# A change to a kernel

A Trainium2 kernel in raw Bass. Each change is traced through the code before it is run; then its result is given, and at the end why.

## The inputs

From the reference program:

~~~python
D_MODEL = 1024
BATCH = 1
SEQ = 1024
DEPTH = 1
DEC_BATCH = 8
DEC_SEQ = 16
PAST_LEN = 256
CHUNK = 64
MIX_WIDTH = D_MODEL
M_HEADS = 4
R_HEADS = 4
M_WIDTH = MIX_WIDTH // 2
R_WIDTH = MIX_WIDTH - M_WIDTH
M_DH = M_WIDTH // M_HEADS
R_DH = R_WIDTH // R_HEADS
IN_WIDTH = 4 * M_WIDTH + 2 * M_HEADS + 4 * R_WIDTH
I_OFF = 4 * M_WIDTH
F_OFF = I_OFF + M_HEADS
ROPE_BASE = 10000.0
PEER_HEADS = 8
PEER_NKEYS = 128
PEER_NEXP = PEER_NKEYS * PEER_NKEYS
PEER_DQ = 256
PEER_TOPK = 16
PEER_BLOCK = 128
LN_EPS = 1e-5
HEAD_EPS = 1e-6
ALPHA = (2.0 * DEPTH) ** 0.25
BETA = (8.0 * DEPTH) ** -0.25
kernel_name = "hymba_mlstm_retention_peer_stream_step"
F32 = jnp.float32
_drawn_inputs = setup_inputs
def setup_inputs(seed: int = 0) -> dict:
    key = jax.random.key(seed)
    ks = jax.random.split(key, 24)
    nrm = lambda k, shp, s: jax.random.normal(k, shp, F32) * s
    D = D_MODEL
    b_in = nrm(ks[10], (DEPTH, IN_WIDTH), 0.02)
    b_in = b_in.at[:, F_OFF:F_OFF + M_HEADS].add(jnp.linspace(3.0, 6.0, M_HEADS))
    w_in = nrm(ks[9], (DEPTH, D, IN_WIDTH), D ** -0.5)
    vcols = jnp.zeros((IN_WIDTH,), F32).at[2 * M_WIDTH:3 * M_WIDTH].set(1.0)
    vcols = vcols.at[F_OFF + M_HEADS + 2 * R_WIDTH:F_OFF + M_HEADS + 3 * R_WIDTH].set(1.0)
    w_in = w_in * (1.0 + (BETA - 1.0) * vcols)
    return {
        "x_prompt": nrm(ks[0], (BATCH, SEQ, D), 1.0),
        "x_sample": nrm(ks[1], (DEC_BATCH, DEC_SEQ, D), 1.0),
        "c_prompt": nrm(ks[2], (BATCH, D), 1.0),
        "c_sample": nrm(ks[3], (DEC_BATCH, D), 1.0),
        "state_mlstm_C": nrm(ks[4], (DEPTH, DEC_BATCH, M_HEADS, M_DH, M_DH), 0.1),
        "state_mlstm_n": nrm(ks[5], (DEPTH, DEC_BATCH, M_HEADS, M_DH), 0.5),
        "state_mlstm_m": nrm(ks[6], (DEPTH, DEC_BATCH, M_HEADS), 0.5),
        "state_ret_S": nrm(ks[7], (DEPTH, DEC_BATCH, R_HEADS, R_DH, R_DH), 0.1),
        "w_ada": nrm(ks[8], (DEPTH, D, 6 * D), D ** -0.5),
        "b_ada": nrm(ks[11], (DEPTH, 6 * D), 0.02),
        "w_in": w_in,
        "b_in": b_in,
        "head_g": 1.0 + nrm(ks[12], (DEPTH, MIX_WIDTH), 0.02),
        "w_out": nrm(ks[13], (DEPTH, MIX_WIDTH, D), BETA * MIX_WIDTH ** -0.5),
        "ln1_g": 1.0 + nrm(ks[14], (DEPTH, D), 0.02),
        "ln1_b": nrm(ks[15], (DEPTH, D), 0.02),
        "w_pq": nrm(ks[16], (DEPTH, D, PEER_HEADS * PEER_DQ), D ** -0.5),
        "sub_keys": nrm(ks[17], (DEPTH, 2, PEER_NKEYS, PEER_DQ // 2), (PEER_DQ // 2) ** -0.5),
        "expert_u": nrm(ks[18], (DEPTH, PEER_NEXP, D), D ** -0.5),
        "expert_v": nrm(ks[19], (DEPTH, PEER_NEXP, D), BETA * PEER_HEADS ** -0.5),
        "ln2_g": 1.0 + nrm(ks[20], (DEPTH, D), 0.02),
        "ln2_b": nrm(ks[21], (DEPTH, D), 0.02),
    }
def setup_inputs(seed=0):
    import zlib
    import numpy as np
    out = dict(_drawn_inputs(seed))
    spreads = {}
    factors = {'head_g': 63.976, 'ln2_g': 24.513, 'ln2_b': 23.392}
    for name, (base, spread) in spreads.items():
        noise = np.random.default_rng([zlib.crc32(name.encode()), seed]).standard_normal(out[name].shape)
        drawn = base * np.exp(spread * noise) if base else spread * noise
        out[name] = __import__('jax').numpy.asarray(drawn.astype(out[name].dtype))
    for name, factor in factors.items():
        out[name] = (out[name] * factor).astype(out[name].dtype)
    return out
~~~

## The kernel

This version passes the check below. Parts that the changes do not touch are left out, as marked.

~~~python
from contextlib import ExitStack
import concourse.bass as bass
from concourse import mybir
F32 = mybir.dt.float32
U32 = mybir.dt.uint32
F32R = mybir.dt.float32r
ALU = mybir.AluOpType
ACT = mybir.ActivationFunctionType
AX = mybir.AxisListType.X
P = 128
D = 1024
KC = D // P
SEQ, SEQS, SLEN = 1024, 8, 16
NP = SEQ // P
NB = NP + 1
SB = NB - 1
# ... lines 17 to 20 left out
MW = H * DH
# ... lines 22 to 26 left out
LN_EPS = 1e-5
HEAD_EPS = 1e-6
# ... lines 29 to 32 left out
NK = 128
# ... lines 34 to 38 left out
ND = 5
# ... lines 40 to 75 left out
    c["iota"] = np.tile(np.arange(NK)[None], (128, 1))
    diff = (t[None, :] - t[:, None]).astype(np.float64)
    dr = [np.where(low.T, np.exp(lg[h] * np.maximum(diff, 0)), 0) for h in range(H)]
    ds = [np.where(lows.T, np.exp(lg[h] * np.maximum(diff, 0)), 0) for h in range(H)]
# ... lines 80 to 86 left out
class Order:
    def __init__(self, eng, sem):
        self.eng, self.sem, self.n = eng, sem, 0
    def link(self, ins):
        self.n += 1
        ins.then_inc(self.sem, 1)
        self.eng.wait_ge(self.sem, self.n)
    def restart(self):
        self.eng.sem_clear(self.sem)
        self.n = 0
def alone(eng):
    eng.sem_inc(TICK[eng.engine], 1)
TICK = {}
def build(nc, a, o):
    with ExitStack() as top:
        def sem(name):
            return top.enter_context(nc.semaphore(name))
        def dram(name, shape):
            return nc.dram_tensor(name, shape, F32).ap()
        for eng in (nc.scalar, nc.vector, nc.gpsimd):
# ... lines 107 to 109 left out
        x1_d = dram("x1_d", [NTOK, D])
        h2_d = dram("h2_d", [NTOK, D])
# ... lines 112 to 118 left out
            hB = mid.enter_context(nc.sbuf_tensor("hB", [P, NB, D], F32))
            gB = mid.enter_context(nc.sbuf_tensor("gB", [P, NB, D], F32))
# ... lines 121 to 123 left out
        with ExitStack() as late:
            def keep(name, shape, dt=F32):
                return late.enter_context(nc.sbuf_tensor(name, shape, dt))
            experts, gates = keep("experts", [P, NG + 1, SLOTS], U32), keep("gates", [P, NG, SLOTS])
            with nc.sbuf_tensor("h2T", [P, KC, TD + P], F32) as h2T:
# ... lines 129 to 137 left out
    cols = slice(part * D, (part + 1) * D)
# ... lines 139 to 144 left out
def modulation_phase(nc, a, sem, mod_d, g2_d, cst, ones, const):
    WCOL = 512
    NCB = 6 * D // WCOL
    NBUF = 3
    ident = const("ident")
    with ExitStack() as ctx:
        def sb(name, shape):
            return ctx.enter_context(nc.sbuf_tensor(name, shape, F32))
# ... lines 153 to 158 left out
        cps = ctx.enter_context(nc.psum_tensor("cps", [P, KC, 9], F32))
        mps = ctx.enter_context(nc.psum_tensor("mod_ps", [9, 2, WCOL], F32))
# ... lines 161 to 222 left out
def mixer_phase(nc, a, o, sem, mod_d, cst, ones, const, hB, gB):
    _, _, C_p, n_p, m_p, S_p, C_s, n_s, m_s, S_s = o
    ident = const("ident")
    with ExitStack() as ctx:
        def sb(name, shape):
            return ctx.enter_context(nc.sbuf_tensor(name, shape, F32))
# ... lines 229 to 236 left out
        G = {n: sb("g_" + n, [P, NB, H]) for n in
# ... lines 238 to 248 left out
        with ExitStack() as c2:
            def sb2(name, shape):
                return c2.enter_context(nc.sbuf_tensor(name, shape, F32))
            NX = 2
# ... lines 253 to 292 left out
                def stats(b):
                    dve.wait_ge(x_in[b % NX], 16 * (b // NX + 1))
                    for i in range(2):
                        ins = dve.bn_stats(st[:, b % 2, i, :], xb[:, b % NX, i * 512:(i + 1) * 512])
                    own.link(ins)
                    own.link(dve.bn_aggr(mv[:, b % 2, :], st[:, b % 2, :, :]))
                    dve.tensor_scalar(mv[:, b % 2, 1:2], mv[:, b % 2, 1:2], LN_EPS, None, ALU.add).then_inc(var_ready, 1)
# ... lines 300 to 430 left out
        with ExitStack() as c2:
            def sb2(name, shape):
                return c2.enter_context(nc.sbuf_tensor(name, shape, F32))
# ... lines 434 to 470 left out
            def rounds(eng, body):
                for grp in range(2):
                    with eng.Fori(0, H // 2) as i:
                        body(grp, i)
# ... lines 475 to 482 left out
                def body(grp, i):
                    for hh in range(2):
                        head = 4 * grp + 2 * i + hh
                        h = 2 * i + hh
                        sp.wait_ge(z_done, NB * (head + 1))
                        sp.wait_ge(z_taken, NB * (head + 1))
                        for dst, src in weights(hh, grp, h):
                            sp.dma_start(dst, src).then_inc(w_in_[hh], 16)
                        sp.wait_ge(state_free[hh], 2 * grp + i + 1)
                        src = a["state_ret_S"] if grp else a["state_mlstm_C"]
                        sp.dma_start(Cs[:, hh, :, 0:DH],
                                     src[0, :, bass.ds(h, 1), :, :].rearrange("b h d e -> d (b h) e")
                                     ).then_inc(cs_in[hh], 16)
                        if not grp:
                            sp.dma_start(Cs[:, hh, :, DH:VW],
                                     a["state_mlstm_n"][0, :, bass.ds(h, 1), :].rearrange("b h d -> d (b h)").unsqueeze(2),
                                     allow_slow_non_contiguous=True).then_inc(cs_in[hh], 16)
# ... lines 500 to 510 left out
                def body(grp, i):
                    for hh in range(2):
                        n = 36 * grp + 18 * i + NB * hh
                        h = 2 * i + hh
                        oc, on, ocs, ons = (S_p, n_p, S_s, n_s) if grp else (C_p, n_p, C_s, n_s)
                        pool.wait_ge(c_ready, n + NP + 1)
                        alone(pool)
                        pool.dma_start(oc[0, 0, bass.ds(h, 1), :, :].rearrange("h d e -> d (h e)"), C[:, hh, 0:DH]
                                       ).then_inc(stored[hh], 16)
                        if not grp:
                            pool.dma_start(n_p[0, 0, bass.ds(h, 1), :].rearrange("h d -> d h"), C[:, hh, DH:VW],
                                           allow_slow_non_contiguous=True).then_inc(stored[hh], 16)
                        pool.wait_ge(c_ready, n + NB + 1)
                        alone(pool)
                        pool.dma_start(ocs[0, :, bass.ds(h, 1), :, :].rearrange("b h d e -> d (b h) e"),
                                       Cs[:, hh, :, 0:DH]).then_inc(stored[hh], 16)
                        if not grp:
                            pool.dma_start(n_s[0, :, bass.ds(h, 1), :].rearrange("b h d -> d (b h)").unsqueeze(2),
                                           Cs[:, hh, :, DH:VW], allow_slow_non_contiguous=True).then_inc(stored[hh], 16)
                        pool.wait_ge(stored[hh], stores_before(grp, i + 1))
                        pool.sem_inc(state_free[hh], 1)
# ... lines 532 to 585 left out
                def body(grp, i):
                    project(grp, i, 0)
                    for j in range(STEPS):
                        if j + 1 < STEPS:
                            project(grp, i, j + 1)
                        small(grp, i, j)
                rounds(pe, body)
            @block.scalar
            def _(act):
                act.wait_ge(zeroed, 3)
                def body(grp, i):
                    for j in range(STEPS):
# ... lines 598 to 607 left out
                        if not grp:
                            act.wait_ge(mrow_done, n + 1)
                            alone(act)
                            act.activation(dm[:, :], m_ps[:, 0, :], ACT.Exp,
                                           bias=G["a"][:, b, bass.ds(2 * i + hh, 1)]).then_inc(dm_ready, 1)
# ... lines 613 to 617 left out
                        scale = (const("interR", H * (b == SB), H)[:, bass.ds(2 * i + hh, 1)] if grp
                                 else G["inter"][:, b, bass.ds(2 * i + hh, 1)])
                        act.activation(xo[:, 0:vw], xo_ps[:, 0:vw], ACT.Copy, scale=scale).then_inc(inter_ready, 1)
                rounds(act, body)
            @block.vector
            def _(dve):
                own = Order(dve, order)
                dve.wait_ge(zeroed, 3)
                def step(grp, i, j):
# ... lines 627 to 635 left out
                    dve.tensor_tensor(zc[:, pb, 0:4 * DH].rearrange("p (c d) -> p c d", c=4), zps[pb][:, :, :],
                                      bh[:, hh, :, :], ALU.add).then_inc(z_taken, 1)
                    dve.wait_ge(z_taken, n + 1 + ZP)
                    k = zc[:, pb, DH:2 * DH]
                    if grp:
# ... lines 641 to 649 left out
                        dve.tensor_tensor(r[:, :, 1, :], r[:, :, 1, :], rt[:, :, 1, :], ALU.add).then_inc(z_ready, 1)
                        dve.wait_ge(z_ready, n - 36 + 1)
# ... lines 652 to 681 left out
                    if not sample:
                        dve.scalar_tensor_tensor(C[:, hh, 0:vw], C[:, hh, 0:vw], dec, kv_ps[:, 0:vw], ALU.mult, ALU.add
                                                 ).then_inc(c_ready, 1)
                    else:
                        dve.wait_ge(cs_in[hh], states_in(grp, i))
                        for bank, (lo, hi) in zip((kv_ps[:, :], flat(m_ps), flat(s_ps)), CHUNKS):
                            for s in range(lo, hi):
                                dc = const("decR", H, H)[:, bass.ds(h, 1)] if grp else decS[:, s, bass.ds(h, 1)]
                                ins = dve.scalar_tensor_tensor(Cs[:, hh, s, 0:vw], Cs[:, hh, s, 0:vw], dc,
                                                               bank[:, (s - lo) * vw:(s - lo + 1) * vw], ALU.mult, ALU.add)
                        ins.then_inc(c_ready, 1)
                def body(grp, i):
                    own.restart()
                    for j in range(STEPS):
                        step(grp, i, j)
                rounds(dve, body)
def output_phase(nc, a, sem, mod_d, x1_d, h2_d, const, hB, gB):
    ident = const("ident")
    NH = 2 * H
    with ExitStack() as ctx:
        def sb(name, shape):
            return ctx.enter_context(nc.sbuf_tensor(name, shape, F32))
        wo = sb("wo", [P, KC, D])
        hg, l1g, l1b = sb("hg", [P, D]), sb("l1g", [P, D]), sb("l1b", [P, D])
# ... lines 706 to 734 stand in the diff
                    for dst, part in ((g1, 2), (sc2, 4), (sh2, 3)):
# ... lines 736 to 761 stand in the diff
                pe.wait_ge(y_ready, b + 1)
                for k in range(KC):
                    mm = pe.transpose(tps[k // 4][:, k % 4, :], y[:, k * P:(k + 1) * P], ident)
                mm.then_inc(yT_ps, 1)
# ... lines 766 to 826 stand in the diff
def routing_phase(nc, a, sem, h2_d, weight_d, const, h2T, experts, gates):
    ident, iota = const("ident"), const("iota")
    QUADS = P // 4
    with ExitStack() as ctx:
        def sb(name, shape, dt=F32):
            return ctx.enter_context(nc.sbuf_tensor(name, shape, dt))
        wq = sb("wq", [P, KC, HC * P])
        keysT = sb("keysT", [P, 2, P])
        h2 = sb("r_h2", [P, D])
        qT = sb("r_qT", [P, HC, P])
        S, S2 = sb("r_S", [P, HC, NK]), sb("r_S2", [P, HC, NK])
        cand = S[:, :, :].rearrange("p a b -> p (a b)").rearrange("p (h n) -> p h n", n=2 * NK)
# ... lines 839 to 842 left out
        pickT = sb("pickT", [P, 3, P])
        partf = part[:, :, :].bitcast(F32)
        gate, zsum = pick[:, 2, :].rearrange("p (h k) -> p h k", h=PH), sb("zsum", [P, PH])
        hotI, hotJ = sb("hotI", [P, 2, 4, NK]), sb("hotJ", [P, 2, 4, NK])
        HP = P // 2
        stage = sb("stage", [P, 2, NK, HP])
        keys = stage[:, 0, 0:4, :].rearrange("p (c a) b -> p c (a b)", c=2)
        qps = [ctx.enter_context(nc.psum_tensor(f"q4{i}", [P, 4, P], F32)) for i in range(2)]
        sps = ctx.enter_context(nc.psum_tensor("s4", [P, HC, NK], F32))
        wps = [ctx.enter_context(nc.psum_tensor(f"w4{i}", [P, 4, NK], F32)) for i in range(2)]
        w_in_, kT_ps, kT_done = sem("r_w"), sem("r_kTp"), sem("r_kT")
        blk_in, h2T_ps, h2T_done, q_ps, q_done, s_ps, s_done, s_free = (
            sem("r_in"), sem("r_h2Tp"), sem("r_h2T"), sem("r_qp"), sem("r_q"), sem("r_sp"), sem("r_s"), sem("r_sf"))
        tv_ready, gexp, pick_ready, pickT_ps, pickT_done = (
            sem("r_tv"), sem("r_gexp"), sem("r_pick"), sem("r_pTp"), sem("r_pT"))
        hotI_ready, hotJ_ready, w_ps, w_done, w_stored, order = (
            sem("r_hi"), sem("r_hj"), sem("r_wp"), sem("r_wd"),
            [sem("r_ws0"), sem("r_ws1")], sem("r_dve"))
        block = ctx.enter_context(nc.Block())
        def rounds(eng, body):
# ... lines 863 to 872 stand in the diff
        @block.sync
        def _(sp):
# ... lines 875 to 884 stand in the diff
                        sp.dma_start(weight_d[:, :, bass.ds((b - 1) * P + half * HP, HP)].rearrange("i j t -> j i t"),
                                     stage[:, half, :, :]).then_inc(w_stored[half], 16)
            rounds(sp, body)
            for half in range(2):
                sp.wait_ge(w_stored[half], 16 * ND)
        @block.tensor
        def _(pe):
            def front(b, slot, q):
                if q == 0:
                    pe.wait_ge(blk_in, 16 * b + 16)
                if q < 2:
                    for k in range(4):
                        at = (4 * q + k) * P
                        mm = pe.transpose(qps[q][:, k, :], h2[:, at:at + P], ident)
                    if q == 1:
                        mm.then_inc(h2T_ps, 1)
                hc = q - Q0
                if 0 <= hc < HC:
# ... lines 903 to 906 left out
                    for k in range(KC):
                        mm = pe.matmul(qps[hc // 4 % 2][:, hc % 4, :], wq[:, k, hc * P:(hc + 1) * P],
                                       h2T[:, k, bass.ds(slot * P, P)], start=(k == 0), stop=(k == KC - 1))
                    if hc % 4 == 3:
                        mm.then_inc(q_ps, 1)
                g = q - S0
                if 0 <= g < 4:
# ... lines 914 to 916 left out
                    for hc in range(4 * g, 4 * g + 4):
                        mm = pe.matmul(sps[:, hc, :], qT[:, hc, :], keysT[:, hc % 2, :], start=True, stop=True)
                    if g == 3:
                        mm.then_inc(s_ps, 1)
            pe.wait_ge(w_in_, 32)
            for c in range(2):
                mm = pe.transpose(qps[0][:, c, :], keys[:, c, :], ident)
            mm.then_inc(kT_ps, 1)
# ... lines 925 to 927 left out
            def body(b, slot, dense, table):
                for q in range(QUADS):
                    if table:
                        n = QUADS * (b - 1) + q
                        pe.wait_ge(hotJ_ready, n + 1)
                        pe.wait_ge(hotI_ready, n + 1)
                        if q >= 2:
                            pe.wait_ge(w_done, n - 1)
                        for t in range(4):
                            mm = pe.matmul(wps[q % 2][:, t, :], hotJ[:, q % 2, t, :], hotI[:, q % 2, t, :],
                                           start=True, stop=True)
                        mm.then_inc(w_ps, 1)
                    if slot is not None:
                        front(b + 1, slot, q)
                if dense:
                    pe.wait_ge(pick_ready, b + 1)
                    for c in range(3):
                        mm = pe.transpose(qps[0][:, c, :], pick[:, c, :], ident)
                    mm.then_inc(pickT_ps, 1)
                    pe.wait_ge(pickT_done, b + 1)
                    pe.wait_ge(w_done, QUADS * b)
            rounds(pe, body)
        @block.scalar
        def _(act):
            def front(b, slot, q):
                if q == 1:
                    act.wait_ge(h2T_ps, b + 1)
# ... lines 955 to 975 left out
            def body(b, slot, dense, table):
                for q in range(QUADS):
                    if q == EXP0:
                        act.wait_ge(tv_ready, b + 1)
                        act.activation(gate, gate, ACT.Exp).then_inc(gexp, 1)
                    if table:
                        if q % (QUADS // 2) == 0:
                            act.wait_ge(w_stored[q // (QUADS // 2)], 16 * (b - 1))
                            alone(act)
                        act.wait_ge(w_ps, QUADS * (b - 1) + q + 1)
                        at = 4 * q % HP
                        act.activation(stage[:, 4 * q // HP, :, at:at + 4].rearrange("j i t -> j t i"),
                                       wps[q % 2][:, :, :], ACT.Copy).then_inc(w_done, 1)
                    if slot is not None:
                        front(b + 1, slot, q)
                if slot is not None:
                    scores(b + 1)
                if dense:
                    act.wait_ge(pickT_ps, b + 1)
                    act.activation(pickT[:, :, :], qps[0][:, 0:3, :], ACT.Copy).then_inc(pickT_done, 1)
            rounds(act, body)
        @block.gpsimd
        def _(pool):
            with pool.Fori(0, ND) as b:
                pool.wait_ge(pickT_done, b + 1)
                alone(pool)
                for q in range(QUADS):
# ... lines 1003 to 1012 stand in the diff
            def top16(values, indices, data, spare, groups, between):
                for q in range(groups):
                    ins = dve.max(values[:, q, 0:8], data[:, q, :])
                own.link(ins)
                between(2)
                for q in range(groups):
                    dve.max_index(indices[:, q, 0:8], values[:, q, 0:8], data[:, q, :])
                    ins = dve.match_replace(spare[:, q, :], values[:, q, 0:8], data[:, q, :], LOWEST)
                    if q % 4 == 3 and q < groups - 1:
                        between(2)
                own.link(ins)
                between(2)
                for q in range(groups):
                    ins = dve.max(values[:, q, 8:16], spare[:, q, :])
                own.link(ins)
                between(2)
                for q in range(groups):
                    ins = dve.max_index(indices[:, q, 8:16], values[:, q, 8:16], spare[:, q, :])
                own.link(ins)
            def body(b, slot, dense, table):
                own.restart()
                quads = iter(range(QUADS))
                def hot(count):
                    for q in range(QUADS):
                        if not table or count == 0:
                            return
                        q = next(quads, None)
                        if q is None:
                            return
                        count -= 1
                        if q == 0:
# ... lines 1044 to 1054 stand in the diff
                top16(sv, si, S, S2, HC, hot)
                hot(1)
                dve.tensor_copy(sif[:, :, :], si[:, :, :])
                v = sv[:, :, :].rearrange("p (h c) k -> p h c k", c=2)
                f = sif[:, :, :].rearrange("p (h c) k -> p h c k", c=2)
                shape = [P, PH, TOPK, TOPK]
                own.link(dve.tensor_tensor(cand[:, :, :].rearrange("p h (i j) -> p h i j", i=TOPK),
                                           v[:, :, 0, :].unsqueeze(3).broadcast_to(shape),
                                           v[:, :, 1, :].unsqueeze(2).broadcast_to(shape), ALU.add))
                spare = S2[:, :, :].rearrange("p a b -> p (a b)").rearrange("p (h n) -> p h n", n=256)
                top16(tv, ti, cand, spare, PH, hot)
                dve.tensor_tensor(gate, tv[:, :, :], tv[:, :, 0:1].broadcast_to([P, PH, TOPK]),
                                  ALU.subtract).then_inc(tv_ready, 1)
# ... lines 1068 to 1074 left out
                for c in range(2):
                    pc = partf[:, c, :].rearrange("p (h k) -> p h k", h=PH).unsqueeze(3).broadcast_to(shape)
                    io = const("iota16").unsqueeze(1).unsqueeze(1).broadcast_to(shape)
                    ins = dve.tensor_tensor(eqs[c], pc, io, ALU.is_equal)
                    hot(1)
                own.link(ins)
                for c in range(2):
                    ins = dve.tensor_tensor(eqs[c], eqs[c], f[:, :, c, :].unsqueeze(2).broadcast_to(shape), ALU.mult)
                    hot(1)
                own.link(ins)
                for c in range(2):
                    ins = dve.tensor_reduce(pick[:, c, :].rearrange("p (h k) -> p h k", h=PH), eqs[c], AX, ALU.add)
# ... lines 1087 to 1105 left out
def expert_phase(nc, a, sem, h2_d, weight_d, const, h2T, h2T_parts, experts, gates, acc):
    ident = const("ident")
    GS = 4
    RS = NK // NG
# ... lines 1110 to 1112 left out
    NU = len(UNITS)
    VB = 4
    HT = TD // 2
    with ExitStack() as ctx:
        def sb(name, shape, dt=F32):
            return ctx.enter_context(nc.sbuf_tensor(name, shape, dt))
# ... lines 1119 to 1126 left out
        h2 = h2T[:, :, TD:TD + P]
        eu, ev = sb("eu", [P, SLOTS], U32), sb("ev", [P, SLOTS], U32)
        dots, wgt = sb("dots", [P, SLOTS]), sb("wgt", [P, SLOTS])
        tps = ctx.enter_context(nc.psum_tensor("t5", [P, KC, P], F32))
        aps = [ctx.enter_context(nc.psum_tensor(f"a5{i}", [P, HT], F32)) for i in range(2)]
        vps = [ctx.enter_context(nc.psum_tensor(f"v5{i}", [P, 512], F32)) for i in range(VB)]
# ... lines 1133 to 1138 left out
        used, sums_done, order = sem("x_used"), sem("x_sums"), sem("x_dve")
        block = ctx.enter_context(nc.Block())
        @block.sync
        def _(sp):
            with sp.Fori(0, NG) as g:
                sp.wait_ge(used, 2 * SLOTS * g)
                sp.dma_start(h2, h2_d[bass.ds(g * P + TD, P), :].rearrange("t (k p) -> t k p", p=P)).then_inc(h2_in, 16)
                for s in range(RS):
                    n, par = RS * g + s, s % 2
                    sp.wait_ge(uT_ps, n + 1)
                    sp.dma_start(ub[:, par, :], a["expert_u"][0, bass.ds(n * NK, NK), :]).then_inc(u_in[par], 16)
                    sp.wait_ge(w_ready, 2 * n + 6)
                    sp.dma_start(wt[:, par, :], weight_d[bass.ds(n, 1), :, :].rearrange("i j t -> j (i t)")
                                 ).then_inc(wt_in[par], 16)
# ... lines 1153 to 1172 left out
        def _(pe):
# ... lines 1174 to 1189 left out
            with pe.Fori(0, NG) as g:
                for s in range(RS):
# ... lines 1192 to 1201 left out
                    for c in range(2):
# ... lines 1203 to 1209 left out
                        mm.then_inc(act_ps, 1)
# ... lines 1211 to 1213 left out
        def _(act):
            act.sem_inc(gelu_done, 2)
            act.activation(hT[0][:, :, :], h2T[:, :, 0:TD], ACT.Copy).then_inc(hi_done, 1)
            with act.Fori(0, NG) as g:
                for s in range(RS):
                    n, par = RS * g + s, s % 2
# ... lines 1220 to 1231 left out
        def _(dve):
            own = Order(dve, order)
            def take(g, s, u):
                t, h = UNITS[u]
                dve.wait_ge(v_ps, NU * (RS // GS) * g + NU * (s // GS) + u + 1)
                dst = acc[:, t, h * 512:(h + 1) * 512]
                dve.tensor_tensor(dst, vps[(NU * (s // GS) + u) % VB][:, :], dst, ALU.add).then_inc(v_taken, 1)
            def gathered(g, k):
# ... lines 1240 to 1247 left out
                dst = acc[:, bass.ds(g + ND, 1), :]
                src = ring[:, r:r + 1, :]
                if k == SLOTS:
                    dve.tensor_scalar(dst, src, wk, None, ALU.mult).then_inc(used, 1)
                else:
                    dve.wait_ge(used, 2 * SLOTS * g + k + RING)
                    dve.scalar_tensor_tensor(dst, src, wk, dst, ALU.mult, ALU.add).then_inc(used, 1)
# ... lines 1255 to 1259 left out
            dve.memset(acc[:, 0:ND, :], 0.0).then_inc(v_taken, VB)
# ... lines 1261 to 1265 left out
            with dve.Fori(0, NG) as g:
                own.restart()
                dve.tensor_copy(ev[:, :].unsqueeze(1), experts[:, bass.ds(g, 1), :]).then_inc(ev_ready, 1)
                dve.wait_ge(h2_in, 16 * g + 16)
                for s in range(RS):
                    n, par = RS * g + s, s % 2
                    if s == RS // 2:
                        dve.wait_ge(used, 2 * SLOTS * g + SLOTS + RING)
                        alone(dve)
                        dve.tensor_copy(eu[:, :].unsqueeze(1), experts[:, bass.ds(g + 1, 1), :]).then_inc(eu_ready, 1)
                        dve.wait_ge(wgelu_done, g + 1)
                        alone(dve)
                        own.link(dve.tensor_tensor(wgt[:, :].unsqueeze(1), wgt[:, :].unsqueeze(1),
                                                   gates[:, bass.ds(g, 1), :], ALU.mult))
                    dve.wait_ge(uT_done, n + 1)
                    dve.tensor_tensor(uT[:, 1, :, :], tps[:, :, :], uT[:, 0, :, :].bitcast(F32), ALU.subtract
# ... lines 1282 to 1287 left out
                    for c in range(2):
                        cols = slice(c * HT, (c + 1) * HT)
                        if c == 0:
                            dve.wait_ge(wt_in[par], 16 * (RS // 2) * g + 16 * (s // 2 + 1))
                        dve.wait_ge(gelu_done, 2 * n + c + 3)
                        dve.tensor_tensor(w[:, s // GS % 2, s % GS, cols], ga[:, cols], wt[:, par, cols], ALU.mult
                                          ).then_inc(w_ready, 1)
            for u in range(NU):
                take(NG, 0, u)
            dve.wait_ge(used, 2 * SLOTS * NG + RING)
            dve.wait_ge(v_taken, NU * (NK // GS + 1) + VB)
def final_phase(nc, a, o, sem, g2_d, x1_d, acc):
    y_p, y_s = o[0], o[1]
# ... lines 1301 to 1312 stand in the diff
                for par in range(2):
                    body(r * 2 + par, r, par)
# ... lines 1315 to 1322 stand in the diff
                for dst, src in ((x1, x1_d), (g2, g2_d)):
                    sp.dma_start(dst[:, par, :], src[bass.ds(b * P, P), :]).then_inc(blk_in[par], 16)
# ... lines 1325 to 1372 stand in the diff
_OUTS = [(1, SEQ, D), (SEQS, SLEN, D), (1, 1, H, DH, DH), (1, 1, H, DH), (1, 1, H), (1, 1, H, DH, DH),
         (1, SEQS, H, DH, DH), (1, SEQS, H, DH), (1, SEQS, H), (1, SEQS, H, DH, DH)]
def kernel(**inputs):
    import numpy as np
    import concourse.bacc as bacc
    from concourse.bass_utils import run_bass_kernel_spmd
    nc = bacc.Bacc("TRN2", target_bir_lowering=False, num_devices=1)
    arrays, args = {}, {}
# ... lines 1381 to 1389 left out
~~~

## The check

Each version is built for the chip and then run in the instruction-level simulator with its race detector on. The run must end, and the outputs must be finite and agree with the reference within bounds. A version can fail by a data race, a semaphore race, a deadlock, NaN or inf, wrong values, a read of memory that it has not written, or a refusal by the build. The simulator fills memory that was never written with NaN and refuses most reads of bytes that still belong to an earlier tile. The race detector takes semaphore waits and drains, with what follows from them, as order. Queue order serves between TensorE's matmuls and transposes, except in the row-tile case below; on another engine it does not order a compute instruction's write after an earlier compute instruction's read, whatever the distance. It also counts as data races, when nothing orders them, two engines on one PSUM bank and 32-partition quadrant, reads included; two matmuls from different row tiles of one tiling mode into one bank and quadrant; and two Pool instructions in which different Q7 cores both read or both write the same 16 partitions, the cores being counted from each operand's start partition. A wait on an engine's compute instruction covers its earlier compute instructions. Most reads of SBUF or PSUM bytes last written under another tensor's name are refused, padding included.

## Change 1, to the kernel above

~~~diff
--- before.py
+++ after.py
@@ -706,29 +706,33 @@
         g1, sc2, sh2 = sb("g1", [P, D]), sb("sc2", [P, D]), sb("sh2", [P, D])
         xb = sb("xo_x", [P, 2, D])
         y = sb("y", [P, D])
+        eps = sb("eps", [P, 2])
         yT = sb("yT", [P, KC, P])
         x1 = sb("x1", [P, 2, D])
         h2 = sb("h2", [P, 2, D])
-        st, mv, sd, rs = sb("st3", [P, NH, 6]), sb("mv3", [P, NH, 2]), sb("sd3", [P, NH]), sb("rs3", [P, NH])
-        st2, mv2, sd2, rs2 = sb("st32", [P, 2, 6]), sb("mv32", [P, 2]), sb("sd32", [P, 1]), sb("rs32", [P, 1])
+        st, mv, sd = sb("st3", [P, NH, 6]), sb("mv3", [P, NH, 2]), sb("sd3", [P, NH])
+        st2, mv2, sd2 = sb("st32", [P, 2, 6]), sb("mv32", [P, 2]), sb("sd32", [P, 1])
         tps = [ctx.enter_context(nc.psum_tensor(f"t3{i}", [P, 4, P], F32)) for i in range(2)]
-        ops = ctx.enter_context(nc.psum_tensor("o3", [P, D], F32))
+        ops = [ctx.enter_context(nc.psum_tensor(f"o3{i}", [P, D], F32)) for i in range(2)]
         w_in_, rows_in, x_in = sem("d_w"), sem("d_rows"), [sem("d_x0"), sem("d_x1")]
-        e_ready, var_ready, sd_ready, y_ready, yT_ps, yT_done, o_done, stored = (
-            sem("d_e"), sem("d_var"), sem("d_sd"), sem("d_y"), sem("d_yTp"), sem("d_yT"), sem("d_o"), sem("d_st"))
+        sig_ready, gate_ready, y_ready, yT_ps, yT_done, o_done, stored = (
+            sem("d_e"), sem("d_g"), sem("d_y"), sem("d_yTp"), sem("d_yT"), sem("d_o"), sem("d_st"))
+        eps_ready, var_ready, sd_ready = sem("d_eps"), sem("d_var"), sem("d_sd")
         x1_ready, h2_ready, order = sem("d_x1r"), sem("d_h2"), sem("d_dve")
         block = ctx.enter_context(nc.Block())
         @block.sync
         def _(sp):
+            sp.dma_start(hg[:, :], a["head_g"][0].partition_broadcast(P)).then_inc(w_in_, 16)
             sp.dma_start(wo[:, :, :], a["w_out"][0].rearrange("(k p) n -> p k n", p=P)).then_inc(w_in_, 16)
-            for dst, src in ((hg, "head_g"), (l1g, "ln1_g"), (l1b, "ln1_b")):
-                sp.dma_start(dst[:, :], a[src][0].partition_broadcast(P)).then_inc(w_in_, 16)
             for dst, part in ((g1, 2), (sc2, 4), (sh2, 3)):
                 load_mod_rows(sp, dst[:, :], mod_d, part, 0, rows_in)
             for b in range(NB):
                 if b >= 2:
                     sp.wait_ge(x1_ready, b - 1)
                 sp.dma_start(xb[:, b % 2, :], x_block(a, b)).then_inc(x_in[b % 2], 16)
+                if b == 0:
+                    for dst, src in ((l1g, "ln1_g"), (l1b, "ln1_b")):
+                        sp.dma_start(dst[:, :], a[src][0].partition_broadcast(P)).then_inc(w_in_, 16)
                 if b == SB:
                     sp.wait_ge(h2_ready, NP)
                     sp.wait_ge(rows_in, 16 * 3 * SEQS)
@@ -736,26 +740,51 @@
                         load_mod_rows(sp, dst[:, :], mod_d, part, SB, rows_in)
         @block.gpsimd
         def _(pool):
+            pool.memset(eps[:, 0:1], HEAD_EPS).then_inc(eps_ready, 1)
+            pool.memset(eps[:, 1:2], LN_EPS).then_inc(eps_ready, 1)
+            def gated(b):
+                pool.wait_ge(sig_ready, b + 1)
+                pool.tensor_tensor(gB[:, b, :], gB[:, b, :], hg[:, :], ALU.mult).then_inc(gate_ready, 1)
+            pool.wait_ge(w_in_, 64)
+            gated(0)
+            gated(1)
             for b in range(NB):
+                if b + 2 < NB:
+                    gated(b + 2)
                 rows = slice(b * P, (b + 1) * P)
                 pool.wait_ge(h2_ready, b + 1)
                 pool.dma_start(x1_d[rows, :], x1[:, b % 2, :]).then_inc(stored, 16)
                 pool.dma_start(h2_d[rows, :], h2[:, b % 2, :]).then_inc(stored, 16)
-                pool.wait_ge(stored, 32 * (b + 1))
+            pool.wait_ge(stored, 32 * NB)
         @block.scalar
         def _(act):
-            for b in range(NB):
-                act.activation(gB[:, b, 0:MW], gB[:, b, 0:MW], ACT.Exp, scale=-1.0)
-                act.activation(y[:, 0:MW], gB[:, b, MW:D], ACT.Exp, scale=-1.0).then_inc(e_ready, 1)
-                act.wait_ge(var_ready, 3 * b + 1)
-                act.activation(sd[:, :], mv[:, :, 1], ACT.Sqrt).then_inc(sd_ready, 1)
+            def root(n, dst, var, which):
+                act.wait_ge(var_ready, n)
+                act.activation(dst, var, ACT.Sqrt, bias=eps[:, which:which + 1]).then_inc(sd_ready, 1)
+            def copy_yT(b):
                 act.wait_ge(yT_ps, b + 1)
                 for i in range(2):
                     cp = act.activation(yT[:, 4 * i:4 * i + 4, :], tps[i][:, :, :], ACT.Copy)
                 cp.then_inc(yT_done, 1)
-                for i in range(2):
-                    act.wait_ge(var_ready, 3 * b + 2 + i)
-                    act.activation(sd2[:, :], mv2[:, 1:2], ACT.Sqrt).then_inc(sd_ready, 1)
+            for b in range(NB):
+                act.activation(gB[:, b, 0:MW], gB[:, b, 0:MW], ACT.Sigmoid)
+            for b in range(NB):
+                act.activation(gB[:, b, MW:D], gB[:, b, MW:D], ACT.Silu).then_inc(sig_ready, 1)
+            act.wait_ge(eps_ready, 2)
+            for b in range(2):
+                root(b + 1, sd[:, :], mv[:, :, 1], 0)
+                copy_yT(b)
+            n = 2
+            for b in range(NB):
+                n += 1
+                root(n, sd2[:, :], mv2[:, 1:2], 1)
+                if b + 2 < NB:
+                    n += 1
+                    root(n, sd[:, :], mv[:, :, 1], 0)
+                n += 1
+                root(n, sd2[:, :], mv2[:, 1:2], 1)
+                if b + 2 < NB:
+                    copy_yT(b + 2)
         @block.tensor
         def _(pe):
             for b in range(NB):
@@ -766,61 +795,73 @@
                 pe.wait_ge(yT_done, b + 1)
                 if b == 0:
                     pe.wait_ge(w_in_, 64)
+                if b >= 2:
+                    pe.wait_ge(x1_ready, b - 1)
                 for c in range(2):
                     for k in range(KC):
-                        mm = pe.matmul(ops[:, c * 512:(c + 1) * 512], yT[:, k, :], wo[:, k, c * 512:(c + 1) * 512],
-                                       start=(k == 0), stop=(k == KC - 1))
+                        mm = pe.matmul(ops[b % 2][:, c * 512:(c + 1) * 512], yT[:, k, :],
+                                       wo[:, k, c * 512:(c + 1) * 512], start=(k == 0), stop=(k == KC - 1))
                 mm.then_inc(o_done, 1)
         @block.vector
         def _(dve):
             own = Order(dve, order)
-            def normalise(b, which, dst, src):
+            asked = [0]
+            def ask(ins):
+                asked[0] += 1
+                ins.then_inc(var_ready, 1)
+                return asked[0]
+            def stats(src):
                 for i in range(2):
                     ins = dve.bn_stats(st2[:, i, :], src[:, i * 512:(i + 1) * 512])
                 own.link(ins)
-                own.link(dve.bn_aggr(mv2[:, :], st2[:, :, :]))
-                dve.tensor_scalar(mv2[:, 1:2], mv2[:, 1:2], LN_EPS, None, ALU.add).then_inc(var_ready, 1)
-                dve.wait_ge(sd_ready, 3 * b + 1 + which)
-                own.link(dve.reciprocal(rs2[:, :], sd2[:, :]))
-                own.link(dve.tensor_scalar(dst, src, mv2[:, 0:1], rs2[:, :], ALU.subtract, ALU.mult))
-            for b in range(NB):
+                return ask(dve.bn_aggr(mv2[:, :], st2[:, :, :]))
+            def normalise(n, dst, src):
+                dve.wait_ge(sd_ready, n)
+                own.link(dve.reciprocal(sd2[:, :], sd2[:, :]))
+                own.link(dve.tensor_scalar(dst, src, mv2[:, 0:1], sd2[:, :], ALU.subtract, ALU.mult))
+            def heads_stats(b):
                 for h in range(NH):
                     ins = dve.bn_stats(st[:, h, :], hB[:, b, h * DH:(h + 1) * DH])
                 own.link(ins)
                 for h in range(NH):
                     ins = dve.bn_aggr(mv[:, h, :], st[:, h, :])
-                own.link(ins)
-                dve.tensor_scalar(mv[:, :, 1], mv[:, :, 1], HEAD_EPS, None, ALU.add).then_inc(var_ready, 1)
-                dve.wait_ge(e_ready, b + 1)
-                own.link(dve.tensor_scalar(gB[:, b, 0:MW], gB[:, b, 0:MW], 1.0, None, ALU.add))
-                own.link(dve.tensor_scalar(y[:, 0:MW], y[:, 0:MW], 1.0, None, ALU.add))
-                dve.reciprocal(gB[:, b, 0:MW], gB[:, b, 0:MW])
-                own.link(dve.reciprocal(y[:, 0:MW], y[:, 0:MW]))
-                own.link(dve.tensor_tensor(gB[:, b, MW:D], gB[:, b, MW:D], y[:, 0:MW], ALU.mult))
-                dve.wait_ge(w_in_, 64)
-                own.link(dve.tensor_tensor(gB[:, b, :], gB[:, b, :], hg[:, :], ALU.mult))
-                dve.wait_ge(sd_ready, 3 * b + 1)
-                own.link(dve.reciprocal(rs[:, :], sd[:, :]))
+                return ask(ins)
+            def heads(n, b):
+                dve.wait_ge(sd_ready, n)
+                own.link(dve.reciprocal(sd[:, :], sd[:, :]))
+                if b >= 1:
+                    dve.wait_ge(yT_ps, b)
                 for h in range(NH):
                     cols = slice(h * DH, (h + 1) * DH)
-                    ins = dve.tensor_scalar(y[:, cols], hB[:, b, cols], mv[:, h, 0:1], rs[:, h:h + 1],
+                    ins = dve.tensor_scalar(y[:, cols], hB[:, b, cols], mv[:, h, 0:1], sd[:, h:h + 1],
                                             ALU.subtract, ALU.mult)
                 own.link(ins)
+                dve.wait_ge(gate_ready, b + 1)
                 dve.tensor_tensor(y[:, :], y[:, :], gB[:, b, :], ALU.mult).then_inc(y_ready, 1)
+                dve.wait_ge(y_ready, b + 1)
+            for b in range(2):
+                heads(heads_stats(b), b)
+            for b in range(NB):
                 xv, hv = x1[:, b % 2, :], h2[:, b % 2, :]
                 if b >= 2:
                     dve.wait_ge(stored, 32 * (b - 1))
                 dve.wait_ge(rows_in, 16 * (3 if b < NP else 6) * SEQS)
                 dve.wait_ge(o_done, b + 1)
-                own.link(dve.tensor_tensor(hv, ops[:, :], g1[:, :], ALU.mult))
+                own.link(dve.tensor_tensor(hv, ops[b % 2][:, :], g1[:, :], ALU.mult))
                 dve.wait_ge(x_in[b % 2], 16 * (b // 2 + 1))
                 ins = dve.scalar_tensor_tensor(hv, xb[:, b % 2, :], ALPHA, hv, ALU.mult, ALU.add)
                 ins.then_inc(x1_ready, 1)
                 dve.wait_ge(x1_ready, b + 1)
-                normalise(b, 1, xv, hv)
+                n1 = stats(hv)
+                if b + 2 < NB:
+                    nh = heads_stats(b + 2)
+                normalise(n1, xv, hv)
                 own.link(dve.tensor_tensor(xv, xv, l1g[:, :], ALU.mult))
                 own.link(dve.tensor_tensor(xv, xv, l1b[:, :], ALU.add))
-                normalise(b, 2, hv, xv)
+                n2 = stats(xv)
+                if b + 2 < NB:
+                    heads(nh, b + 2)
+                normalise(n2, hv, xv)
                 own.link(dve.tensor_tensor(hv, hv, sc2[:, :], ALU.mult))
                 dve.tensor_tensor(hv, hv, sh2[:, :], ALU.add).then_inc(h2_ready, 1)
                 dve.wait_ge(h2_ready, b + 1)
@@ -863,10 +904,8 @@
             body(0, 1, True, False)
             with eng.Fori(1, ND) as b:
                 body(b, b + 1, True, True)
-            body(ND, ND, False, True)
-            with eng.Fori(ND + 1, SB) as b:
-                body(b, ND, False, False)
-            body(SB, None, False, False)
+            for b in range(ND, NB):
+                body(b, ND if b < SB else None, False, b == ND)
         Q0 = 4
         S0 = Q0 + HC + 2
         EXP0 = 24
@@ -875,10 +914,12 @@
             sp.dma_start(wq[:, :, :], a["w_pq"][0].rearrange("(k p) n -> p k n", p=P)).then_inc(w_in_, 16)
             sp.dma_start(keys, a["sub_keys"][0].rearrange("c n d -> n c d")).then_inc(w_in_, 16)
             sp.dma_start(h2[:, :], h2_d[0:P, :]).then_inc(blk_in, 16)
+            sp.wait_ge(h2T_ps, 1)
+            sp.dma_start(h2[:, :], h2_d[P:2 * P, :]).then_inc(blk_in, 16)
             def body(b, slot, dense, table):
-                if slot is not None:
-                    sp.wait_ge(h2T_ps, b + 1)
-                    sp.dma_start(h2[:, :], h2_d[bass.ds((b + 1) * P, P), :]).then_inc(blk_in, 16)
+                if not (isinstance(b, int) and b + 2 >= NB):
+                    sp.wait_ge(h2T_ps, b + 2)
+                    sp.dma_start(h2[:, :], h2_d[bass.ds((b + 2) * P, P), :]).then_inc(blk_in, 16)
                 if table:
                     for half in range(2):
                         sp.wait_ge(w_done, QUADS * (b - 1) + QUADS // 2 * (half + 1))
@@ -1003,10 +1044,10 @@
                     if q >= 2:
                         pool.wait_ge(w_ps, QUADS * b + q - 1)
                         alone(pool)
-                    for t in range(4):
-                        ins = pool.tensor_scalar(hotJ[:, q % 2, t, :], iota, pickT[:, 1, 4 * q + t:4 * q + t + 1], None,
-                                                 ALU.is_equal)
-                    ins.then_inc(hotJ_ready, 1)
+                    for t in range(4 * q, 4 * q + 4):
+                        ins = pool.tensor_scalar(hotI[:, q % 2, t % 4, :], iota, pickT[:, 0, t:t + 1],
+                                                 pickT[:, 2, t:t + 1], ALU.is_equal, ALU.mult)
+                    ins.then_inc(hotI_ready, 1)
         @block.vector
         def _(dve):
             own = Order(dve, order)
@@ -1044,11 +1085,9 @@
                             dve.wait_ge(pickT_done, b)
                         if q >= 2:
                             dve.wait_ge(w_ps, QUADS * (b - 1) + q - 1)
-                        for t in range(4):
-                            at = 4 * q + t
-                            ins = dve.tensor_scalar(hotI[:, q % 2, t, :], iota, pickT[:, 0, at:at + 1],
-                                                    pickT[:, 2, at:at + 1], ALU.is_equal, ALU.mult)
-                        ins.then_inc(hotI_ready, 1)
+                        dve.tensor_tensor(hotJ[:, q % 2, :, :], iota.unsqueeze(1).broadcast_to([P, 4, NK]),
+                                          pickT[:, 1, 4 * q:4 * q + 4].unsqueeze(2).broadcast_to([P, 4, NK]),
+                                          ALU.is_equal).then_inc(hotJ_ready, 1)
                 hot(2)
                 dve.wait_ge(s_done, b + 1)
                 alone(dve)
@@ -1301,12 +1340,12 @@
     with ExitStack() as ctx:
         def sb(name, shape):
             return ctx.enter_context(nc.sbuf_tensor(name, shape, F32))
-        l2g, l2b = sb("l2g", [P, D]), sb("l2b", [P, D])
+        l2g, l2b, eps = sb("l2g", [P, D]), sb("l2b", [P, D]), sb("f_eps", [P, 1])
         x1, g2, z = sb("f_x1", [P, 2, D]), sb("f_g2", [P, 2, D]), sb("f_z", [P, 2, D])
-        st, mv, sd, rs = sb("f_st", [P, 2, 6]), sb("f_mv", [P, 2]), sb("f_sd", [P, 1]), sb("f_rs", [P, 1])
+        st, mv, sd = sb("f_st", [P, 2, 2, 6]), sb("f_mv", [P, 2, 2]), sb("f_sd", [P, 2])
         rows_in, blk_in = sem("f_rows"), [sem("f_in0"), sem("f_in1")]
-        x_used, var_ready, sd_ready, y_ready, y_stored, order = (
-            sem("f_used"), sem("f_var"), sem("f_sd"), sem("f_y"), sem("f_st"), sem("f_dve"))
+        x_used, var_ready, sd_ready, z_ready, y_stored, order, pool_order, eps_ready = (
+            sem("f_used"), sem("f_var"), sem("f_sd"), sem("f_z"), sem("f_st"), sem("f_dve"), sem("f_pool"), sem("f_eps"))
         block = ctx.enter_context(nc.Block())
         def rounds(eng, body):
             with eng.Fori(0, NP // 2) as r:
@@ -1315,8 +1354,6 @@
             body(SB, NP // 2, 0)
         @block.sync
         def _(sp):
-            sp.dma_start(l2g[:, :], a["ln2_g"][0].partition_broadcast(P)).then_inc(rows_in, 16)
-            sp.dma_start(l2b[:, :], a["ln2_b"][0].partition_broadcast(P)).then_inc(rows_in, 16)
             sp.sem_inc(x_used, 2)
             def body(b, r, par):
                 sp.wait_ge(x_used, b + 1)
@@ -1325,48 +1362,61 @@
             rounds(sp, body)
         @block.gpsimd
         def _(pool):
-            with pool.Fori(0, NP // 2) as r:
-                for par in range(2):
-                    pool.wait_ge(y_ready, r * 2 + par + 1)
+            own = Order(pool, pool_order)
+            pool.memset(eps[:, :], LN_EPS).then_inc(eps_ready, 1)
+            pool.dma_start(l2g[:, :], a["ln2_g"][0].partition_broadcast(P)).then_inc(rows_in, 16)
+            pool.dma_start(l2b[:, :], a["ln2_b"][0].partition_broadcast(P)).then_inc(rows_in, 16)
+            pool.wait_ge(rows_in, 32)
+            def body(b, r, par):
+                own.restart()
+                pool.wait_ge(z_ready, b + 1)
+                alone(pool)
+                own.link(pool.tensor_tensor(z[:, par, :], z[:, par, :], l2g[:, :], ALU.mult))
+                own.link(pool.tensor_tensor(z[:, par, :], z[:, par, :], l2b[:, :], ALU.add))
+                if isinstance(b, int):
+                    pool.dma_start(y_s.rearrange("b t d -> (b t) d"), z[:, par, :]).then_inc(y_stored, 16)
+                else:
                     alone(pool)
-                    pool.dma_start(y_p[0, bass.ds((r * 2 + par) * P, P), :], z[:, par, :]).then_inc(y_stored, 16)
-            pool.wait_ge(y_ready, NB)
-            pool.dma_start(y_s.rearrange("b t d -> (b t) d"), z[:, 0, :]).then_inc(y_stored, 16)
+                    pool.dma_start(y_p[0, bass.ds(b * P, P), :], z[:, par, :]).then_inc(y_stored, 16)
+            rounds(pool, body)
             pool.wait_ge(y_stored, 16 * NB)
         @block.scalar
         def _(act):
+            act.wait_ge(eps_ready, 1)
             def body(b, r, par):
                 act.wait_ge(var_ready, b + 1)
-                act.activation(sd[:, :], mv[:, 1:2], ACT.Sqrt).then_inc(sd_ready, 1)
+                act.activation(sd[:, par:par + 1], mv[:, par, 1:2], ACT.Sqrt, bias=eps[:, :]).then_inc(sd_ready, 1)
             rounds(act, body)
         @block.vector
         def _(dve):
             own = Order(dve, order)
-            dve.wait_ge(rows_in, 32)
-            def body(b, r, par):
-                own.restart()
+            def add(b, r, par, before):
                 v = z[:, par, :]
                 dve.wait_ge(blk_in[par], 32 * r + 32)
-                if isinstance(r, int) or par is None:
-                    dve.wait_ge(y_stored, 16 * (b - 1))
-                else:
-                    dve.wait_ge(y_stored, 16 * b)
-                alone(dve)
+                if before is not None:
+                    dve.wait_ge(y_stored, 16 * before)
+                    alone(dve)
                 own.link(dve.tensor_tensor(z[:, par:par + 1, :], acc[:, bass.ds(b, 1), :], g2[:, par:par + 1, :], ALU.mult))
                 own.link(dve.scalar_tensor_tensor(v, x1[:, par, :], ALPHA, v, ALU.mult, ALU.add))
                 dve.sem_inc(x_used, 1)
                 for i in range(2):
-                    ins = dve.bn_stats(st[:, i, :], v[:, i * 512:(i + 1) * 512])
+                    ins = dve.bn_stats(st[:, par, i, :], v[:, i * 512:(i + 1) * 512])
                 own.link(ins)
-                own.link(dve.bn_aggr(mv[:, :], st[:, :, :]))
-                dve.tensor_scalar(mv[:, 1:2], mv[:, 1:2], LN_EPS, None, ALU.add).then_inc(var_ready, 1)
+                dve.bn_aggr(mv[:, par, :], st[:, par, :, :]).then_inc(var_ready, 1)
+            def normalise(b, par):
                 dve.wait_ge(sd_ready, b + 1)
                 alone(dve)
-                own.link(dve.reciprocal(rs[:, :], sd[:, :]))
-                own.link(dve.tensor_scalar(v, v, mv[:, 0:1], rs[:, :], ALU.subtract, ALU.mult))
-                own.link(dve.tensor_tensor(v, v, l2g[:, :], ALU.mult))
-                dve.tensor_tensor(v, v, l2b[:, :], ALU.add).then_inc(y_ready, 1)
-            rounds(dve, body)
+                v = z[:, par, :]
+                own.link(dve.reciprocal(sd[:, par:par + 1], sd[:, par:par + 1]))
+                dve.tensor_scalar(v, v, mv[:, par, 0:1], sd[:, par:par + 1], ALU.subtract, ALU.mult).then_inc(z_ready, 1)
+            add(0, 0, 0, None)
+            with dve.Fori(0, NP // 2) as r:
+                own.restart()
+                add(r * 2 + 1, r, 1, r * 2)
+                normalise(r * 2, 0)
+                add(r * 2 + 2, r + 1, 0, r * 2 + 1)
+                normalise(r * 2 + 1, 1)
+            normalise(SB, 0)
 _INS = ["x_prompt", "x_sample", "c_prompt", "c_sample", "state_mlstm_C", "state_mlstm_n", "state_mlstm_m",
         "state_ret_S", "w_ada", "b_ada", "w_in", "b_in", "head_g", "w_out", "ln1_g", "ln1_b", "w_pq", "sub_keys",
         "expert_u", "expert_v", "ln2_g", "ln2_b"]
~~~

### Trace

1. Hunks in order.
- Output phase allocation: adds `eps` and a second `ops` accumulator, drops `rs` and `rs2`, adds `gate_ready` and `eps_ready`.
- Output sync: `hg` and `wo` load first, `l1g` and `l1b` after block 0 of `xb`; all count on `w_in_`.
- Output gpsimd: two memsets, `gated(b)` on `gB`, and `wait_ge(stored, ...)` moves out of the loop.
- Output scalar: Sigmoid and Silu in place on `gB`, then numbered `root` calls and `copy_yT`.
- Output tensor: `ops[b % 2]` with a wait on `x1_ready`.
- Output vector: head work for block b+2 is folded into block b.
- Routing: unrolled tail, `h2` prefetched one block earlier, `hotI` to Pool and `hotJ` to Vector.
- Final phase: multiplies by `l2g` and adds of `l2b` move to Pool, statistics split by `par`, Vector pipelined by one block.

2. Output PSUM and operands. Two `tps` take one bank each and two `ops` take two each: 6 of 8 banks. Pool touches only `gB`, `hg`, `eps`, all SBUF. Each `bias=eps[:, which:which+1]` is a [P,1] pointer, written by memset and read after `act.wait_ge(eps_ready, 2)`. This fits.

3. Is `w_in_` = 64 reachable where it is awaited? `hg` gives 16, `wo` 32, `l1g` 48, `l1b` 64, and sync waits for nothing computed before the last of them. Vector reads `l1g` only after `o_done`, which follows PE's wait for 64. That question closes.

4. Gates. Scalar writes both halves of `gB`, and the Silu increments `sig_ready`. Its wait also covers the earlier Sigmoid. Pool multiplies and increments `gate_ready`; `heads` waits for b+1. Could Pool be stuck on `h2_ready` while Vector needs a gate? At b=0 Vector's `heads(nh, 2)` needs `gate_ready` 3, and Pool runs `gated(2)` before waiting for `h2_ready` 1. At b=6 it runs `gated(8)` before `h2_ready` 7. No cycle. The old exponentials, plus one, reciprocals and product amount to the same sigmoid and silu.

5. Root numbering. Vector asks heads 0 = 1 and heads 1 = 2. Block 0 asks 3 (`mv2`), 4 (`mv`) and 5 (`mv2`); Scalar's loop serves 3 with `sd2`, 4 with `sd`, 5 with `sd2`. Block 6 asks 21, 22, 23; blocks 7 and 8 ask 24, 25 and 26, 27. `copy_yT(2)` follows root 5, asked before Vector's `heads(4, 2)`, so it cannot block that root. `sd2` is overwritten only after the next request, which follows the linked reads of `normalise`.

6. `y`, `yT`, `ops`. `heads(b)` waits `yT_ps` >= b before overwriting `y`. PE transposes block b after its matmuls of b-1, so Scalar's `yT_ps` wait covers those reads of `yT`. At b=2 PE reuses `ops[0]` after `x1_ready` 1, which follows Vector's linked read. At b=8 it waits for 7, covering block 6. The `xb` refill uses the same count.

7. Stores of `x1` and `h2`. Before, Pool executed `pool.wait_ge(stored, 32 * (b + 1))` each trip, so block b+1's stores could not be issued until block b's had landed. Now only `pool.wait_ge(stored, 32 * NB)` follows the loop. Vector still has `dve.wait_ge(stored, 32 * (b - 1))` before writing slot b % 2.
At b=2 the wait is 32, meant for block 0's two stores from slot 0. Which increments can be outstanding? Block 0's `h2_ready` 1 releases two DMAs, 16 each. Block 1's `h2_ready` 2 releases two more, from slot 1, on the same `stored`. Vector waits for no store in blocks 0 or 1, and Pool waits only for `h2_ready`. All four can be in flight, with 64 increments possible against a wait for 32.

8. Does queue order rescue it? The Trainium skill's DMA page says that DMAs through one engine or queue are not ordered in their writes, and that two DMAs in flight sharing one semaphore can meet a wait before the earlier has landed. Here 16 from block 0's `x1_d` store and 16 from block 1's can make 32 while block 0's `h2_d` store still reads `h2[:, 0, :]`. Vector then writes `hv` for block 2 into that slot.
At b=5 the wait is 128, with block 4's stores issued and block 3's perhaps outstanding, as Vector's previous wait (96 at b=4) covers blocks 0 to 2 only. At b=8 the wait is 224, needing block 6, while block 7's stores may count. Other waits do not help: `h2_ready` is Vector's own signal, and `x1_ready`, `o_done` and `rows_in` follow no store. So this wait can be met by different increments.

9. Could the target be strict enough anyway? Covering everything issued would need 64 at b=2; 32 is half of that. By contrast `x_in[b % 2]` is split by slot and its refill follows consumption. The finding stands.

10. Routing. Prologue loads block 0, then block 1 after `h2T_ps` 1; body(0) loads block 2 after 2; body(4) loads 6; body(6) loads 8 after 8; bodies 7 and 8 load none. One load is outstanding at a time, so `blk_in` is sound. The hot tables: Pool waits `pickT_done` b+1 and `w_ps` 32b+q-1, Vector the matching b-1 form. PE waits for both ready semaphores; `hotJ` still holds the comparison alone and `hotI` the gated one. Lines between `hot` calls are left out.

11. Final phase. `add(2r+1)` waits `y_stored` 16*2r; store 2r needs `normalise(2r)`, later on Vector, so exactly stores 0..2r-1 can count. `add(2r+2)` waits 16*(2r+1), with store 2r+1 equally unissued. The store of the same slot follows Pool's reads and the `z_ready` signal, so `sd` and `mv` of that slot are free too. At the end `blk_in[0]` needs 160, five blocks of 32. Pool's linked product and sum precede its DMA. The eps and row loads are awaited.

12. Weighing: spaces, gates, root numbers, routing and final counts hold on the printed lines. The fault met first is `stored`: the removed per-block wait lets two blocks' stores share one semaphore under an intermediate threshold, from b=2 onwards. The consequent overwrite of a stored slot is a data hazard behind it, but the ambiguous wait itself is what a detector would meet first. The remaining doubt is whether the detector treats same-queue store increments as ordered. The forecast is a semaphore race.

Verdict before the run: it fails with a semaphore race (chance of passing: 17 in 100).

### Result

The version failed with a semaphore race.

~~~text
SemaphoreRace: DVE (I-5236) waits for semaphore $179 d_st >= 32, which can be met by Pool (I-4650) (incremented it to 16), Pool (I-4651) (incremented it to 32) and also by Pool (I-4651) (incremented it to 32), Pool (I-4655) (incremented it to 48): on hardware the wait may pass after either.
~~~

## Trying a fix

Steps 7 and 8 found this: DVE's `d_st >= 32` is block 0's count, met by I-4650 and I-4651 or, by I-4655, evidently block 1's store. A repair must order each block's stores after the previous block's landing; waiting just before issue suffices, without another semaphore.

~~~diff
--- before.py
+++ after.py
@@ -754,4 +754,6 @@
                 rows = slice(b * P, (b + 1) * P)
                 pool.wait_ge(h2_ready, b + 1)
+                if b:
+                    pool.wait_ge(stored, 32 * b)
                 pool.dma_start(x1_d[rows, :], x1[:, b % 2, :]).then_inc(stored, 16)
                 pool.dma_start(h2_d[rows, :], h2[:, b % 2, :]).then_inc(stored, 16)
~~~

Block b's stores now start after all 32 * b earlier increments, so those of block b-1 follow everything Vector's 32 * (b - 1) counts. Pool's new wait counts every store then issued, and depends on nothing Vector has yet to do, so no cycle arises. Gating of block b+2 still precedes it, with stores in flight. No space or semaphore is added. The remaining risk is a fault in the routing or final phase, hidden until now. Chance of passing: 87 in 100.

The patched version passed the check.

The run confirms the patch, which was not run on a chip: `pool.wait_ge(stored, 32 * b)` cures the race and keeps Pool's gating ahead of the wait. It gives up overlap between consecutive blocks' stores, more order than the two slots need. Hence the cause's "must order each block's stores after the previous block's landing" is too strong: one semaphore per slot would also separate the counts.

## Why change 1 failed

The deciding rule is in the Trainium skill's DMA page: two DMAs in flight that share a semaphore can satisfy a wait before the earlier has landed. Vector's wait also stood in the earlier passing kernel, where Pool's `pool.wait_ge(stored, 32 * (b + 1))` kept a block's stores unissued until the previous block's had landed. Change 1 removed that wait, so a chip could store overwritten rows; the version was not run on one.

The trace in hindsight. The forecast was right, and steps 7 and 8 decided it. Recounted, 128 at b=5 and 224 at b=8 stand, against blocks 0 to 3 and 0 to 6. Step 2 is false in "Pool touches only `gB`, `hg`, `eps`": that holds for its compute instructions in the output phase, but Pool also starts the DMAs reading `x1` and `h2`, the stores of step 7. Step 7's "Pool waits only for `h2_ready`" leaves out the `sig_ready` wait in `gated`, which follows no store either. Step 8's example of two whole sixteens is false for a chip: each store posts one increment on each of 16 engines, and within one ring a later write comes after an earlier read, so all 16 from block 1's store would mean that block 0's reads are over. The danger is a mixed count: eight engines that have finished both blocks' stores give 32 while another engine still reads block 0's rows. Step 12's doubt about same-queue increments is settled: the message counts them as unordered. Step 10 leaves lines between the `hot` calls unseen; the patched version passed with them in place.

To carry over. When a change removes a wait that kept DMAs on one completion semaphore apart, check every intermediate threshold: can increments from a later DMA, ordered neither after the wait nor after the increments that it counts, stand in for those of the one the wait needs?
